# Two hybrid layers: convolution, gated recurrence, feed-forward, memory attention, chunked mLSTM

A Trainium2 kernel in raw Bass, and a series of changes to it. Each change is traced through the code, then its result is given.

Each engine has a `Queue` whose instructions are recorded first and played at the end; `op` and `dma` return a (semaphore, count) token, and every ordering between engines is a wait on such tokens, with 16 counts for each DMA. Matrix products run on the PE as three terms of hi and lo parts, into PSUM banks that `bank` hands out in turn. Weight blocks follow `plan`: a load into one of two `raw` halves, then a split into one of three slots that `weights` returns. The last stage walks eight chunks with `front` and `back`; for each pair of chunks `gate_heads` splits the gated heads, `multiply_out` writes the pair's rows into the two `x3` buffers on ACT, and `norm_rows` scales them in place on DVE and stores them to `out`. The next pair's copies into `x3` wait on `x3_read`, the token of the store that last read the buffer.

## The inputs

The reference program's inputs, by name, type and shape:

~~~text
x: float32 [1, 1024, 1024]
g_mix: float32 [1, 1024]
w_in: float32 [1, 1024, 7168]
b_in: float32 [1, 7168]
conv_a_w: float32 [1, 31, 1024]
conv_a_b: float32 [1, 1024]
ln_g: float32 [1, 1024]
ln_b: float32 [1, 1024]
w_a_out: float32 [1, 1024, 1024]
conv_b_w: float32 [1, 4, 1536]
conv_b_b: float32 [1, 1536]
w_rg_a: float32 [1, 16, 96, 96]
b_rg_a: float32 [1, 1536]
w_rg_x: float32 [1, 16, 96, 96]
b_rg_x: float32 [1, 1536]
lam: float32 [1, 1536]
w_b_out: float32 [1, 1536, 1024]
w_o: float32 [1, 1024, 1024]
g_mlp: float32 [1, 1024]
w_1: float32 [1, 1024, 4096]
w_2: float32 [1, 4096, 1024]
g_final: float32 [1024]
mem_2: float32 [1, 256, 1024]
norm_g_2: float32 [1, 1024]
w_in_2: float32 [1, 1024, 4616]
b_gates_2: float32 [1, 8]
conv_w_2: float32 [1, 4, 1024]
conv_b_2: float32 [1, 1024]
mlstm_norm_g_2: float32 [1, 512]
pool_w_2: float32 [1, 4, 128, 128]
pool_scale_2: float32 [1, 512]
mem_norm_g_2: float32 [1, 1024]
w_mem_kv_2: float32 [1, 1024, 1024]
w_out_2: float32 [1, 1536, 1024]
final_norm_g_2: float32 [1024]
~~~

## The kernel

This version passes the check below. Parts that the changes do not touch are left out, as marked.

~~~python
import concourse.bass as bass
from concourse import mybir
from contextlib import ExitStack
F32 = mybir.dt.float32
F32R = mybir.dt.float32r
ALU = mybir.AluOpType
ACT = mybir.ActivationFunctionType
P = 128
HALF = 512
KB = 1024
SEQ = 1024
D = 1024
D_RNN = 1536
HEADS, HEAD = 16, 96
TAPS_A, TAPS_B = 31, 4
LAG = 1
D_FF = 4096
EPS = 1e-6
LRU_C = 8.0
GROUP = 512
HD = 128
NH = GROUP // HD
TAPS_C = 4
N_MEM = 256
WINDOWS = (2, 4, 8, 16)
NT = SEQ // P
DT = D // P
BIG = 3.0e38
Z_VA, Z_GA, Z_XB, Z_GB, Z_SA, Z_SB = 0, D, 2 * D, 2 * D + D_RNN, 2 * D + 2 * D_RNN, 3 * D + 2 * D_RNN
Y_QK, Y_V, Y_O, Y_ZA = 0, 2 * GROUP, 3 * GROUP, 4 * GROUP
Y_G = 5 * GROUP
Y_U = Y_G + 2 * NH
Y_ZB, Y_QC, Y_ZC = Y_U + GROUP, Y_U + 2 * GROUP, Y_U + 3 * GROUP
PARAMS = [("g_mix", 8), ("b_in", 56), ("conv_a_b", 8), ("ln_g", 8), ("ln_b", 8), ("conv_b_b", 12),
# ... lines 35 to 37 left out
ROWS = sum(n for _, n in PARAMS)
assert ROWS == 4 * P
class Queue:
    def __init__(self, sem):
        self.sem, self.count, self.program = sem, 0, []
    def op(self, make, *waits, inc=True):
        self.program.append((list(flat(waits)), make, (self.sem, 1) if inc else None))
        self.count += inc
        return self.sem, self.count
    def dma(self, make, landing, *waits):
        landing.count += 16
        self.program.append((list(flat(waits)), make, (landing.sem, 16)))
        return landing.sem, landing.count
    def wait(self, *waits):
        self.program.append((list(flat(waits)), None, None))
# ... lines 53 to 65 left out
    def __init__(self, sem):
        self.sem, self.count = sem, 0
def flat(waits):
    for w in waits:
        if isinstance(w, list):
            yield from flat(w)
        elif w is not None:
            yield w
def build_program(nc, A, out, stop=None):
    ctx = ExitStack()
    with ctx:
        sem = lambda name: ctx.enter_context(nc.semaphore(name))
# ... lines 78 to 87 left out
        def sb(name, where, offset, shape, dt=F32):
            n = 4
            for s in shape[1:]:
                n *= s
            assert region[where] + offset + n <= ends[where], name
            return nc.alloc_sbuf_tensor_at(name, shape, dt, offset=region[where] + offset)
# ... lines 94 to 112 left out
        C = lambda name, j: par[:, offsets[name] + j:offsets[name] + j + 1]
        CH = lambda name, j: parh[:, offsets[name] + j:offsets[name] + j + 1]
        banks = [ctx.enter_context(nc.psum_tensor(f"bank{i}", [P, HALF], F32)) for i in range(8)]
        NB = 7
        free = [[] for _ in range(NB)]
        turn = [0]
        def bank():
            i = turn[0] % NB
            turn[0] += 1
            was = free[i]
            assert was is not None, "the bank's reader isn't known yet"
            free[i] = None
            return i, banks[i], was
# ... lines 126 to 136 left out
        def load(i):
            key, pieces, kt, cols, clear = plan[i]
            r, n = i % 2, kt * cols
            waits = [raw_free[r]]
            if clear:
                waits = [pool.op(lambda e: e.memset(raw[r][:], 0.0), waits)]
            view = raw[r][:, 0:n].rearrange("p (k c) -> p k c", k=kt)
            for where, src in pieces:
                got = sp.dma(lambda e, d=view[:, :, where[0]:where[1]], s=src: e.dma_start(d, s), raw_landed[r], waits)
            return got
        loads = {}
# ... lines 148 to 160 left out
        def weights(key):
            i = at_use[0]
            assert plan[i][0] == key, (plan[i][0], key)
            at_use[0] += 1
            for j in range(i, min(i + 3, len(plan))):
                if j not in ready:
                    if j >= 3 and split_free[j % 3] is None:
                        break
                    split(j)
            assert i in ready
            split_free[i % 3] = None
            return ready[i], i % 3
        def need(key, src, row0, kt, col0, cols):
            piece = src[row0:row0 + kt * P, col0:col0 + cols].rearrange("(k p) c -> p k c", p=P)
            plan.append((key, [((0, cols), piece)], kt, cols, False))
        def product(target, terms, waits, start=True, stop=True):
            last = len(terms) - 1
            done = None
            for n, (lh, ll, rh, rl, tokens) in enumerate(terms):
                for m, (l, r) in enumerate(((lh, rh), (lh, rl), (ll, rh))):
                    first, end = start and n == 0 and m == 0, n == last and m == 2
                    done = pe.op(lambda e, l=l, r=r, a=first, b=end and stop: e.matmul(target, l, r, start=a, stop=b,
                                                                                skip_group_check=True),
                                 waits if n == 0 and m == 0 else [], tokens if m == 0 else [], inc=end)
            return done
        def pair(name, where, offset, n, width=SEQ):
            return ([sb(f"{name}_hi{i}", where, offset + 8 * width * i, [P, width], F32R) for i in range(n)],
                    [sb(f"{name}_lo{i}", where, offset + 8 * width * i + 4 * width, [P, width], F32R) for i in range(n)])
        cut = lambda half: slice(half * HALF, (half + 1) * HALF)
        def split_value(hi, lo, value, waits, over=()):
            a = act.op(lambda e: e.activation(hi, value, ACT.Copy), waits, list(over))
            b = dve.op(lambda e: e.tensor_tensor(lo, value, hi.bitcast(F32), ALU.subtract), a, waits, list(over))
            return [a, b]
        def outputs(key, kt, cols, rhs, tokens, consume, k0=0):
# ... lines 195 to 231 left out
        def rstd_of(columns, inv_n, waits):
            v = stat[:, columns]
            t = dve.op(lambda e: e.tensor_scalar(v, v, inv_n, EPS, ALU.mult, ALU.add), waits)
            t = act.op(lambda e: e.activation(v, v, ACT.Sqrt), t)
            return dve.op(lambda e: e.reciprocal(v, v), t)
# ... lines 237 to 239 left out
        for t in range(NT):
# ... lines 241 to 243 left out
            normed.append(dve.op(lambda e, t=t: e.tensor_scalar(x_in[:, t, :], x_in[:, t, :], stat[:, t:t + 1], None,
                                                                ALU.mult), r))
        def evacuate_split(hi, lo, source, scale, waits):
            a = act.op(lambda e: e.activation(hi, source, ACT.Copy, scale=scale), waits)
            b = dve.op(lambda e: e.scalar_tensor_tensor(lo, source, scale, hi.bitcast(F32), ALU.mult, ALU.subtract), a, waits)
            return [a, b]
        for half in range(2):
# ... lines 251 to 262 left out
        NG, GT = D_RNN // (3 * P), 3
        def plan_xb(g):
            for t in range(GT):
                need(("xb", g, t), w_in, 0, DT, Z_XB + (g * GT + t) * P, P)
        def plan_gb(g):
            for t in range(GT):
                need(("gb", g, t), w_in, 0, DT, Z_GB + (g * GT + t) * P, P)
        def plan_a(names, j):
            for name, col in (("va", Z_VA), ("ga", Z_GA), ("sb", Z_SB), ("sa", Z_SA)):
                if name in names:
                    need((name, j), w_in, 0, DT, col + j * P, P)
# ... lines 274 to 293 left out
        FC = D_FF // D
# ... lines 295 to 303 left out
        G = [sb(f"gelu{t}", "g", o + 4096 * t, [P, SEQ]) for t in range(GT)]; o += 4096 * GT
        vg = pair("vg", "g", o, GT); o += 8192 * GT
        T1, T2, T3 = (sb(f"lru{i}", "g", o + 4096 * i, [P, SEQ]) for i in range(3)); o += 3 * 4096
        PAD_B = TAPS_B - 1
        PAIRS = [(0, 0), (1, 0), (0, 1), (1, 1), (2, 1), (1, 2), (2, 2)]
# ... lines 309 to 326 left out
        NR = D_RNN // P
# ... lines 328 to 352 left out
            def take(c, half, b, done, j=j, evac=evac):
                evac.append(act.op(lambda e: e.activation(xb_in[:, PAD_B + half * HALF:PAD_B + (half + 1) * HALF], b[:],
                                                          ACT.Identity, bias=C("b_in", Z_XB // P + j)), done, xb_read[0], got_par))
                return evac[-1]
# ... lines 357 to 371 left out
                def take(c, half, b, done, j=j, t=t, evac=evac):
                    evac.append(act.op(lambda e: e.activation(G[t][:, cut(half)], b[:], ACT.Identity,
                                                              bias=C("b_in", Z_GB // P + j)), done, G_read[t], got_par))
                    return evac[-1]
# ... lines 376 to 447 left out
        EDGE = [0, 4224 + 16 * 4096]
        uc = [sb(f"uc{j}", "g", 4224 + 4096 * j, [P, SEQ]) for j in range(DT)]
        sa = [sb(f"sa{j}", "g", 4224 + 4096 * (DT + j), [P, SEQ]) for j in range(DT)]
        PAD_A = TAPS_A - 1
# ... lines 452 to 467 left out
        def taps(n):
            while n and todo:
                try:
                    next(todo[0])
                    n -= 1
                except StopIteration:
                    todo.pop(0)
# ... lines 475 to 478 left out
            def take(c, half, b, done):
                u_half.append(act.op(lambda e: e.activation(u_in[n][:, PAD_A + half * HALF:PAD_A + (half + 1) * HALF], b[:], ACT.Identity,
                                     bias=CH("b_in", Z_VA // P + j), scale=0.5), done, u_read[n], got_parh))
                return u_half[-1]
            outputs(("va", j), DT, P, h, h_got, take)
            def take(c, half, b, done):
                t = act.op(lambda e: e.activation(uc[j][:, cut(half)], b[:], ACT.Tanh, bias=CH("b_in", Z_GA // P + j), scale=0.5),
                           done, over_uc[j], got_parh)
                at = u_in[n][:, PAD_A + half * HALF:PAD_A + (half + 1) * HALF]
                u_got.append(dve.op(lambda e: e.scalar_tensor_tensor(at, uc[j][:, cut(half)], 1.0, at, ALU.add, ALU.mult), t,
                                    u_half[half]))
                return t
# ... lines 491 to 493 left out
            def take(c, half, b, done):
                t = act.op(lambda e: e.activation(sa[j][:, cut(half)], b[:], ACT.Tanh, bias=CH("b_in", Z_SB // P + j), scale=0.5),
                           done, stage_b)
                m_got[j][half] = dve.op(lambda e: e.scalar_tensor_tensor(yb[j][:, cut(half)], sa[j][:, cut(half)], 1.0,
                                        yb[j][:, cut(half)], ALU.add, ALU.mult), t, yb_got[j][half])
                return t
            outputs(("sb", j), DT, P, h, h_got, take)
            taps(8)
            def take(c, half, b, done):
                sa_got[j][half] = act.op(lambda e: e.activation(sa[j][:, cut(half)], b[:], ACT.Tanh, bias=CH("b_in", Z_SA // P + j),
                                         scale=0.5), done, m_got[j][half])
                return sa_got[j][half]
# ... lines 506 to 539 left out
        def column_sums(tiles, got, rhs, width, col0=0):
            done = None
            for j in range(len(tiles)):
                for t in range(NT):
                    done = pe.op(lambda e, j=j, t=t: e.matmul(stat_bank[:, width * t:width * (t + 1)],
                                 tiles[j][:, t * P:(t + 1) * P], rhs(j), start=j == 0 and t == 0, stop=j == len(tiles) - 1,
                                 skip_group_check=True), got[j], stat_free[0] if j == 0 else [], inc=t == NT - 1)
            return done
        def spread(column, waits, half):
            i, b, was = bank()
            for q in range(4):
                t = half * 4 + q
                done = pe.op(lambda e, t=t, q=q: e.matmul(b[:, q * P:(q + 1) * P], stat[:, column + t:column + t + 1].broadcast_to([P, P]),
                             ident[:], start=True, stop=True), waits, was, inc=q == 3)
            return i, b, done
# ... lines 555 to 581 left out
        for half in range(2):
# ... lines 583 to 588 left out
            for j in range(DT + 1):
# ... lines 590 to 598 left out
                if j:
                    un_got[j - 1][half] = split_value(un[0][j - 1][:, cut(half)], un[1][j - 1][:, cut(half)], uc[j - 1][:, cut(half)],
                                                      [s_got[j - 1]], [h_last])
        mx = pair("mx", "g", 0, DT)
# ... lines 603 to 606 left out
            def take(c, half, b, done, j=j):
                s = dve.op(lambda e: e.scalar_tensor_tensor(sa[j][:, cut(half)], sa[j][:, cut(half)], 1.0, b[:], ALU.add, ALU.mult), done,
                           sa_got[j][half])
                s = dve.op(lambda e: e.tensor_tensor(yb[j][:, cut(half)], yb[j][:, cut(half)], sa[j][:, cut(half)], ALU.add), s,
                           m_got[j][half])
                gated.append(s)
                return s
# ... lines 614 to 620 left out
        xcols = [sb(f"xcols{n}", "g", 64 * KB + 2048 * n, [P, NT // 2, P]) for n in range(2)]
        l_xc = [landing(f"xc{n}") for n in range(2)]
        xc_read = [gated, gated]
        squares = [sb(f"squares{n}", "g", 68 * KB + 2048 * n, [P, HALF]) for n in range(2)]
        squares_read = [gated, gated]
        def half_squares(j, half, rhs, width, buffer, over, got):
            s = act.op(lambda e: e.activation(buffer[:], x1[j][:, cut(half)], ACT.Square), got, over)
            for q in range(NT // 2):
                t = half * NT // 2 + q
                done = pe.op(lambda e, t=t, q=q: e.matmul(stat_bank[:, width * t:width * (t + 1)], buffer[:, q * P:(q + 1) * P], rhs,
                             start=j == 0 and t == 0, stop=j == DT - 1, skip_group_check=True), s,
                             stat_free[0] if j == 0 else [], inc=q == NT // 2 - 1)
            return done
        h2 = pair("h2", "h", 0, DT)
        h2_got = [[None, None] for _ in range(DT)]
        for j in range(DT):
            (hi, lo, wgot), slot = weights(("wo", j))
            for half in range(2):
                n = half
                got = sp.dma(lambda e, n=n, j=j, half=half: e.dma_start(xcols[n][:], x_rows[:, half * 4:half * 4 + 4, j * P:(j + 1) * P]),
                             l_xc[n], xc_read[n], uc_done)
                i, b, was = bank()
                terms = [(hi[:, k, :], lo[:, k, :], mx[0][k][:, cut(half)], mx[1][k][:, cut(half)], mx_got[k][half])
                         for k in range(DT)]
                split_free[slot] = product(b[:], terms, [was, wgot], stop=False)
# ... lines 646 to 660 left out
        def temporary():
            n = turns[0] % len(tmp)
            turns[0] += 1
            return n, tmp[n], tmp_read[n]
        def find_factor():
# ... lines 666 to 671 left out
            for half in range(2):
                i, b, done = spread(0, r, half)
                factor_got[half] = act.op(lambda e, b=b, half=half: e.activation(factor[:, cut(half)], b[:], ACT.Copy), done, xc_read)
                free[i] = [factor_got[half]]
        def scaled(hl, got, source, source_got, column, gain, r, over):
            held = [spread(column, r, half) for half in range(2)]
            for half, (i, b, done) in enumerate(held):
                for j in range(DT):
                    if j % 4 == 0:
                        yield
                    n, tt, was = temporary()
                    z = dve.op(lambda e, j=j, tt=tt, b=b, half=half: e.scalar_tensor_tensor(tt[:], source[j][:, cut(half)], gain(j), b[:],
                               ALU.mult, ALU.mult), done, was, source_got[j][half])
                    got[j][half] = split_value(hl[0][j][:, cut(half)], hl[1][j][:, cut(half)], tt[:], [z], over)
                    tmp_read[n] = got[j][half]
                free[i] = [z]
# ... lines 688 to 695 left out
        NM = N_MEM // P
# ... lines 697 to 699 left out
        km = sb("km", "g", 0, [P, NH, N_MEM])
        vm = sb("vm", "g", 4 * KB, [P, NM, GROUP])
        l_mem = landing("mem")
        sqm = [sb(f"sqm{n}", "h", 32 * KB + 4096 * n, [P, SEQ]) for n in range(2)]
        sqm_read = [None, None]
        w_in2, w_kv, w_out2 = A["w_in_2"][0], A["w_mem_kv_2"][0], A["w_out_2"][0]
        for c in range(2 * GROUP // P):
            need(("kv", c), w_kv, 0, DT, c * P, P)
        gate_cols = lambda c: w_in2[:, c:c + NH].rearrange("(k p) c -> p k c", p=P)
        plan.append((("gates",), [((0, NH), gate_cols(Y_G)), ((32, 32 + NH), gate_cols(Y_G + NH))], DT, P, True))
        for g in range(NH):
            need(("u", g), w_in2, 0, DT, Y_U + g * P, P)
            need(("zb", g), w_in2, 0, DT, Y_ZB + g * P, P)
            need(("pw", g), A["pool_w_2"][0, g], 0, 1, 0, P)
        for c in range(4):
            need(("ob", c), w_out2, GROUP, NH, c * 2 * P, 2 * P)
        for g in range(NH):
            need(("qc", g), w_in2, 0, DT, Y_QC + g * P, P)
            need(("zc", g), w_in2, 0, DT, Y_ZC + g * P, P)
        for c in range(4):
            need(("oc", c), w_out2, 2 * GROUP, NH, c * 2 * P, 2 * P)
        for j in range(2 * NH):
            need(("qk", j), w_in2, 0, DT, Y_QK + j * P, P)
        for g in range(NH):
            need(("v", g), w_in2, 0, DT, Y_V + g * P, P)
        for g in range(NH):
            need(("o", g), w_in2, 0, DT, Y_O + g * P, P)
        for g in range(NH):
            need(("za", g), w_in2, 0, DT, Y_ZA + g * P, P)
        for c in range(3):
            need(("oa", c), w_out2, 0, NH, c * 2 * P, 2 * P)
        def stat_tile(j, n_last, rhs, width, buffer, over, got):
            s = act.op(lambda e: e.activation(buffer[:], x1[j][:], ACT.Square), got, over)
            for t in range(NT):
                done = pe.op(lambda e, t=t: e.matmul(stat_bank[:, width * t:width * (t + 1)], buffer[:, t * P:(t + 1) * P], rhs,
                             start=j == 0 and t == 0, stop=j == n_last, skip_group_check=True), s,
                             stat_free[0] if j == 0 else [], gf_got, inc=t == NT - 1)
            return done
        def inner(j, half, b, done):
            n, tt, was = temporary()
            z = dve.op(lambda e: e.scalar_tensor_tensor(tt[:], b[:], 0.0, factor[:, cut(half)], ALU.max, ALU.mult), done, was,
                       factor_got[half])
            z2 = act.op(lambda e: e.activation(tt[:], tt[:], ACT.Square), z)
            ff_got[j][half] = split_value(ff[0][j][:, cut(half)], ff[1][j][:, cut(half)], tt[:], [z2], [ff_read[0]])
            tmp_read[n] = ff_got[j][half]
            return z
        for f in range(FC):
            for j in range(DT):
                if (f, j) == (0, 0):
                    first, held = turn[0], []
                    outputs(("w1", f, j), DT, P, h2, h2_got, lambda c, half, b, done: held.append((half, b, done)))
                    find_factor()
                    for half, b, done in held:
                        free[(first + half) % NB] = [inner(j, half, b, done)]
                else:
                    h2_last = outputs(("w1", f, j), DT, P, h2, h2_got, lambda c, half, b, done, j=j: inner(j, half, b, done))
            if f == FC - 1:
                mem_got = sp.dma(lambda e: e.dma_start(mem_in[:], A["mem_2"][0].rearrange("(t p) d -> p t d", p=P)), l_mem, h2_last)
            for j in range(DT):
                def take(c, half, b, done, j=j):
                    x1_got[j][half] = dve.op(lambda e: e.tensor_tensor(x1[j][:, cut(half)], x1[j][:, cut(half)], b[:], ALU.add), done,
                                             x1_got[j][half])
                    return x1_got[j][half]
                last = outputs(("w2", f, j), DT, P, ff, ff_got, take)
                if f == FC - 1 and j:
                    sqm_read[(j - 1) % 2] = stat_tile(j - 1, DT - 1, GF2[:, j - 1, :], 2, sqm[(j - 1) % 2], [sqm_read[(j - 1) % 2], h2_last],
                                                      x1_got[j - 1])
                if f == FC - 1 and j in (1, 2):
                    t = j - 1
                    s = act.op(lambda e, t=t: e.activation(mem_sq[:], mem_in[:, t, :], ACT.Square, accum_out=stat[:, 16 + t:17 + t]),
# ... lines 770 to 775 left out
        if stop == "first":
            l_out = landing("out")
            for j in range(DT):
                fin = sp.dma(lambda e, j=j: e.dma_start(out[j], x1[j][:]), l_out, x1_got[j])
            sp.wait(fin)
            finish(nc, ctx, pe, act, dve, pool, sp)
            return
        tmp[:] = [sb(f"tmp_2_{n}", "g", 64 * KB + 2048 * n, [P, HALF]) for n in range(4)]
# ... lines 784 to 810 left out
        for c in range(2 * NH):
            if c >= NH:
# ... lines 813 to 815 left out
                next(scaling, None)
            (hi, lo, wgot), slot = weights(("kv", c))
            i, b, was = bank()
            if c < NH:
                terms = [(hi[:, k, :], lo[:, k, :], mn[0][k][:], mn[1][k][:], mn_got[k]) for k in range(DT)]
                split_free[slot] = done = product(b[:, 0:N_MEM], terms, [was, wgot])
                km_got[c] = act.op(lambda e, c=c, b=b: e.activation(km[:, c, :], b[:, 0:N_MEM], ACT.Copy), done, ff_last)
                free[i] = [km_got[c]]
            else:
                for q in range(NM):
                    terms = [(mn[0][k][:, q * P:(q + 1) * P], mn[1][k][:, q * P:(q + 1) * P], hi[:, k, :], lo[:, k, :], mn_got[k])
                             for k in range(DT)]
                    split_free[slot] = done = product(b[:, q * P:(q + 1) * P], terms, [was, wgot])
# ... lines 829 to 841 left out
        bias = small[:, 80:82]
        l_bias = landing("bias")
        bias_got = sp.dma(lambda e: e.dma_start(bias[0:NH, 0:1], A["b_gates_2"][:, 0:NH].rearrange("l n -> n l")), l_bias)
        bias_got = sp.dma(lambda e: e.dma_start(bias[32:32 + NH, 0:1], A["b_gates_2"][:, NH:2 * NH].rearrange("l n -> n l")), l_bias)
        gate_evac = []
        def take(c, half, b, done):
            a = act.op(lambda e: e.activation(row[0][0:NH, cut(half)], b[0:NH, :], ACT.Identity, bias=bias[0:NH, 0:1]), done, bias_got,
                       ff_last)
            f = act.op(lambda e: e.activation(row[1][32:32 + NH, cut(half)], b[32:32 + NH, :], ACT.Identity, bias=bias[32:32 + NH, 0:1]),
                       done, bias_got)
            gate_evac.extend([a, f])
            return [a, f]
        outputs(("gates",), DT, P, h3, h3_got, take)
        R = lambda n: row[n][0:NH, :]
# ... lines 856 to 875 left out
        rows_dram = nc.dram_tensor("rows_dram", (2, NH, SEQ), F32).ap()
        mp_dram = nc.dram_tensor("mp_dram", (NH, NT), F32).ap()
        sz_dram = nc.dram_tensor("sz_dram", (NH, P, SEQ), F32).ap()
        l_rowout, l_mb, l_nb, l_mp = landing("rowout"), landing("mb"), landing("nb"), landing("mp")
        rows_out = [sp.dma(lambda e: e.dma_start(rows_dram[0], R(1)), l_rowout, m_row),
                    sp.dma(lambda e: e.dma_start(rows_dram[1], R(4)), l_rowout, nb_row),
                    sp.dma(lambda e: e.dma_start(mp_dram, mp4), l_rowout, m_row)][-1]
        mp_got = sp.dma(lambda e: e.dma_start(mprev[:].rearrange("p (h c) -> p h c", h=NH), mp_dram.partition_broadcast(P)), l_mp, rows_out)
        def silu2(dst, b, done, over, scratch, scratch_read):
            t = act.op(lambda e: e.activation(scratch, b, ACT.Tanh, scale=0.5), done, scratch_read)
            return dve.op(lambda e: e.scalar_tensor_tensor(dst, scratch, 1.0, b, ALU.add, ALU.mult), t, over)
        def add_outputs(key, hl, got):
            for c4 in range(4):
                def take(c, half, b, done, c4=c4):
                    j = c4 * 2 + c
                    y1_got[j][half] = dve.op(lambda e: e.tensor_tensor(y1[j][:, cut(half)], y1[j][:, cut(half)], b[:], ALU.add), done,
                                             y1_got[j][half])
                    return y1_got[j][half]
                last = outputs((key, c4), NH, 2 * P, hl, got, take)
            return last
        PAD_U = 16
# ... lines 897 to 906 left out
            def take(c, half, b, done):
                evac.append(act.op(lambda e: e.activation(uw[0][:, PAD_U + half * HALF:PAD_U + (half + 1) * HALF], b[:], ACT.Copy), done,
                                   uw_read))
                return evac[-1]
# ... lines 911 to 933 left out
            def take(c, half, b, done):
                n, tt, was = temporary()
                t = silu2(zb[:, cut(half)], b[:], done, zb_read, tt[:], was)
                tmp_read[n] = t
                zb_got.append(t)
                return t
# ... lines 940 to 964 left out
        SCALE = float(HD) ** -0.5
        qc_read = zc_read = pt_read = [uw_read, zb_read]
        pr_read, pr_got = [[uw_read, zb_read]] * (NT // 2), [None] * (NT // 2)
        for g in range(NH):
            q_got = []
            def take(c, half, b, done):
                q_got.append(act.op(lambda e: e.activation(qc[:, cut(half)], b[:], ACT.Copy), done, qc_read))
                return q_got[-1]
# ... lines 973 to 993 left out
            def take(c, half, b, done):
                n, tt, was = temporary()
                zc_got.append(silu2(zc[:, cut(half)], b[:], done, zc_read, tt[:], was))
                tmp_read[n] = zc_got[-1]
                return zc_got[-1]
# ... lines 999 to 1010 left out
            for half in range(2):
# ... lines 1012 to 1019 left out
                zc_read.append(t)
                yc_got[g][half] = split_value(yc[0][g][:, cut(half)], yc[1][g][:, cut(half)], tt[:], [t], [yp_last])
                tmp_read[n] = yc_got[g][half]
            pt_read = done
# ... lines 1024 to 1030 left out
        PAD_C = TAPS_C - 1
        work_read = [[dve.op(lambda e, n=n: e.memset(work[n][:, 0:PAD_C], 0.0), before)] for n in range(2)]
        q_got, k_got = [None] * NH, [None] * NH
        for j in range(2 * NH):
            dst = (q_all if j < NH else k_all)[:, j % NH, :]
            evac, w0 = [], work[0]
            def take(c, half, b, done, w0=w0):
                evac.append(act.op(lambda e: e.activation(w0[:, PAD_C + half * HALF:PAD_C + (half + 1) * HALF], b[:], ACT.Copy), done,
                                   work_read[0]))
                return evac[-1]
            outputs(("qk", j), DT, P, h3, h3_got, take)
            t = evac
            for m in range(TAPS_C):
# ... lines 1044 to 1046 left out
                else:
                    t = dve.op(lambda e, w=w, s=s, dst=dst: e.scalar_tensor_tensor(dst, s, w, dst, ALU.mult, ALU.add), t)
            work_read[0] = [t]
            s = act.op(lambda e, dst=dst: e.activation(work[1][:, PAD_C:PAD_C + SEQ], dst, ACT.Tanh), t, work_read[1])
            t = dve.op(lambda e, dst=dst: e.scalar_tensor_tensor(dst, work[1][:, PAD_C:PAD_C + SEQ], 1.0, dst, ALU.add, ALU.mult), s)
            work_read[1] = [t]
            if j >= NH:
                t = dve.op(lambda e, dst=dst: e.tensor_scalar(dst, dst, SCALE, None, ALU.mult), t)
            (q_got if j < NH else k_got)[j % NH] = t
        v_got = []
        for g in range(NH):
            w0, evac, n = work[g % 2], [], g % 2
            def take(c, half, b, done, w0=w0):
                evac.append(act.op(lambda e: e.activation(w0[:, cut(half)], b[:], ACT.Copy), done, work_read[n]))
                return evac[-1]
            outputs(("v", g), DT, P, h3, h3_got, take)
            for half in range(2):
# ... lines 1064 to 1069 left out
                free[i] = [v_got[-1]]
            work_read[n] = [done]
        o_got = []
        for g in range(NH):
            def take(c, half, b, done):
                o_got.append(act.op(lambda e, g=g: e.activation(o_all[:, g, cut(half)], b[:], ACT.Tanh, scale=0.5), done, before))
                return o_got[-1]
            outputs(("o", g), DT, P, h3, h3_got, take)
        l_sz, l_szin = landing("sz"), landing("szin")
        sz_out = None
        for g in range(NH):
            w0, n, parts = work[g % 2], g % 2, []
            def take(c, half, b, done, w0=w0):
                t = act.op(lambda e: e.activation(w0[:, cut(half)], b[:], ACT.Tanh, scale=0.5), done, work_read[n])
                parts.append(dve.op(lambda e: e.scalar_tensor_tensor(w0[:, cut(half)], w0[:, cut(half)], 1.0, b[:], ALU.add, ALU.mult), t))
                return parts[-1]
            h3_last = outputs(("za", g), DT, P, h3, h3_got, take)
            sz_out = sp.dma(lambda e, g=g, w0=w0: e.dma_start(sz_dram[g], w0[:, 0:SEQ]), l_sz, parts)
            work_read[n] = [sz_out]
        NP, PAIR = NT // 2, 2 * P
        both = lambda p: slice(p * PAIR, (p + 1) * PAIR)
        mb = sb("mb", "h", 0, [P, NH, SEQ])
        nb = sb("nb", "h", 16 * KB, [P, NH, SEQ])
        mb_got, nb_got, wa_got = [], [], []
        for p in range(NP):
            mb_got.append(sp.dma(lambda e, p=p: e.dma_start(mb[:, :, both(p)], rows_dram[0, :, both(p)].partition_broadcast(P)),
                                 landing(f"mb{p}"), h3_last, rows_out))
            nb_got.append(sp.dma(lambda e, p=p: e.dma_start(nb[:, :, both(p)], rows_dram[1, :, both(p)].partition_broadcast(P)),
                                 landing(f"nb{p}"), h3_last, rows_out))
        o = 32 * KB
        buf = {}
        for name in ("dec", "qa", "pts", "kts"):
            for n in range(2):
                buf[name, n] = sb(f"{name}{n}", "h", o, [P, NH, P]); o += 2048
        dens = sb("dens", "h", o, [P, NH, P]); o += 2048
        sqs = sb("sqs", "h", o, [P, NH, P]); o += 2048
        ones_sq = sb("ones_sq", "h", o, [P, P]); o += 512
        mean_sq = sb("mean_sq", "h", o, [P, P]); o += 512
        x3 = [sb(f"x3_{n}", "h", o + 4096 * n, [P, D]) for n in range(2)]
        state = sb("state", "g", 64 * KB, [P, NH, P])
        nstate = sb("nstate", "g", 66 * KB, [P, 8])
        grow = sb("grow", "g", 66 * KB + 64, [P, D])
        sz = sb("sz", "g", 16 * KB, [P, NH, SEQ])
        ya_hi = sb("ya_hi", "g", 32 * KB, [P, NP, NH, PAIR], F32R)
        ya_lo = sb("ya_lo", "g", 0, [P, NH, SEQ], F32R)
        ones_got = dve.op(lambda e: e.memset(ones_sq[:], 1.0), h3_last)
        mean_got = dve.op(lambda e: e.memset(mean_sq[:], 1.0 / HD), h3_last)
        last_blocks = [weights(("oa", c))[0] for c in range(3)]
        last_raw = sb("last_raw", "h", o, [P, NH, PAIR])
        last_hi, last_lo = (sb(f"last_{n}", "raw", 4096 * m, [P, NH, PAIR], F32R) for m, n in enumerate(("hi", "lo")))
        late = {}
        def late_loads():
            t = sp.dma(lambda e: e.dma_start(last_raw[:], w_out2[0:GROUP, 3 * PAIR:4 * PAIR].rearrange("(k p) c -> p k c", p=P)),
                       landing("last_raw"), h3_last)
            late["gain"] = sp.dma(lambda e: e.dma_start(grow[:], A["final_norm_g_2"].partition_broadcast(P)), landing("grow"), sz_out,
                                  work_read)
            t = split_value(last_hi[:], last_lo[:], last_raw[:], [t], raw_free)
            last_blocks.append((last_hi, last_lo, t))
            x3_read[:] = t, t
        xc_view = xcol[:].rearrange("p (c h) -> p h c", h=NH)
        w_view, a_view = wcol[:].rearrange("p (h c) -> p h c", h=NH), acol[:].rearrange("p (h c) -> p h c", h=NH)
        mp_view = mprev[:].rearrange("p (h c) -> p h c", h=NH)
        flat2 = lambda t: t[:].rearrange("p h t -> p (h t)")
        read = {k: [] for k in buf}
        dens_read, sqs_read = [None], [None]
        state_got, state_read = [[]], [sz_out, work_read]
        ready_front, v2_got, sn_got, keys_read, values_read = [None] * NT, [None] * NT, [None] * NT, [None] * NT, [None] * NT
        def front(c):
            n, p, tok = c % 2, c // 2, slice(c * P, (c + 1) * P)
            mbc = mb[:, :, tok]
            dec, qa, pts, kts = (buf[name, n] for name in ("dec", "qa", "pts", "kts"))
            if c % 2 == 0:
                cs, ends = slice(c, c + 2), mb[:, :, c * P + P - 1:(c + 2) * P:P]
                t = dve.op(lambda e: e.tensor_tensor(w_view[:, :, cs], xc_view[:, :, cs], ends, ALU.subtract), mb_got[p], xcol_got)
                w = act.op(lambda e: e.activation(w_view[:, :, cs], w_view[:, :, cs], ACT.Exp), t)
                t = dve.op(lambda e: e.tensor_tensor(a_view[:, :, cs], mp_view[:, :, cs], ends, ALU.subtract), mb_got[p], mp_got)
                wa_got.append([w, act.op(lambda e: e.activation(a_view[:, :, cs], a_view[:, :, cs], ACT.Exp), t)])
            t = dve.op(lambda e: e.tensor_tensor(dec[:], mask[:].unsqueeze(1).broadcast_to([P, NH, P]), mbc, ALU.subtract),
                       mask_got, mb_got[p], read["dec", n])
            for g in range(NH):
                dec_got = act.op(lambda e, g=g: e.activation(dec[:, g, :], dec[:, g, :], ACT.Exp, bias=xcol[:, c * NH + g:c * NH + g + 1]),
                                 t, xcol_got)
            i, b, was = bank()
# ... lines 1153 to 1173 left out
        def back(c):
# ... lines 1175 to 1204 left out
            read["kts", n] = [done]
            values_read[c] = done
            updates = []
            for g in range(NH):
# ... lines 1209 to 1212 left out
                    col = acol[:, g * NT + c:g * NT + c + 1]
                    updates.append(dve.op(lambda e, g=g, col=col: e.scalar_tensor_tensor(state[:, g, :], state[:, g, :], col,
                                   b3[:, g * P:(g + 1) * P], ALU.mult, ALU.add), done, wa_got[p], state_got[0]))
                    updates.append(dve.op(lambda e, g=g, col=col: e.scalar_tensor_tensor(nstate[:, g:g + 1], nstate[:, g:g + 1], col,
                                   stat_bank[:, g:g + 1], ALU.mult, ALU.add), done, wa_got[p], state_got[0]))
            free[i] = [updates]
            state_got[0] = updates
            stat_free[0] = [updates]
            t = act.op(lambda e: e.activation(dens[:], nb[:, :, tok], ACT.Exp), nb_got[p], dens_read[0])
            s = act.op(lambda e: e.activation(sqs[:], o_view, ACT.Square), sn, sqs_read[0])
            a = act.op(lambda e: e.activation(b2[:], b2[:], ACT.Abs), den_done)
            t = dve.op(lambda e: e.tensor_tensor(flat2(dens), b2[:], flat2(dens), ALU.max), t, a)
            free[den_i] = [t]
            t = act.op(lambda e: e.activation(dens[:], dens[:], ACT.Square, scale=2.0 * EPS ** 0.5), t)
            i, b4, was = bank()
            done = pe.op(lambda e: e.matmul(b4[:], mean_sq[:], flat2(sqs), start=True, stop=True), was, s, mean_got)
            sqs_read[0] = done
            v2 = dve.op(lambda e: e.tensor_tensor(q_all[:, :, tok], b4[:].rearrange("p (h t) -> p h t", h=NH), dens[:], ALU.add), done, t,
                        keys_read[c], qa_got)
            free[i] = [v2]
            dens_read[0] = v2
            v2_got[c], sn_got[c] = v2, sn
        l_out = landing("out")
        out_rows = out.rearrange("b (t p) d -> p (b t) d", p=P)
        sz_got, sums_got, x3_read, stores = [None] * NP, [None] * NT, [None, None], []
        part = small[:, 120:120 + 2 * NT].rearrange("p (t c) -> p t c", c=2)
        l_szs = [l_szin] + [landing(f"szin{p}") for p in range(1, NP)]
        def gate_load(p):
            sz_got[p] = sp.dma(lambda e: e.dma_start(sz[:, :, both(p)], sz_dram[:, :, both(p)].rearrange("h p t -> p h t")), l_szs[p],
                               sz_out, keys_read[2 * p], keys_read[2 * p + 1])
        def norm_rows(p):
            v = stat[:, 2 * p:2 * p + 2]
            t = dve.op(lambda e: e.tensor_tensor(v, part[:, 2 * p:2 * p + 2, 0], part[:, 2 * p:2 * p + 2, 1], ALU.add), sums_got[2 * p],
                       sums_got[2 * p + 1])
            r = rstd_of(slice(2 * p, 2 * p + 2), 1.0 / D, t)
            for t in (2 * p, 2 * p + 1):
                z = dve.op(lambda e, t=t: e.scalar_tensor_tensor(x3[t % 2][:], x3[t % 2][:], stat[:, t:t + 1], grow[:], ALU.mult,
                                                                 ALU.mult), r, late["gain"])
                stores.append(sp.dma(lambda e, t=t: e.dma_start(out_rows[:, t, :], x3[t % 2][:]), l_outs[t % 2], z))
                x3_read[t % 2] = stores[-1]
        l_outs = [l_out, landing("out1")]
        def gate_heads(p):
            ov, hi, lo = o_all[:, :, both(p)], ya_hi[:, p, :, :], ya_lo[:, :, both(p)]
            qv = q_all[:, :, both(p)]
            t = act.op(lambda e: e.activation(qv, qv, ACT.Sqrt), v2_got[2 * p:2 * p + 2])
            t = dve.op(lambda e: e.reciprocal(qv, qv), t)
            for g in range(NH):
                t = dve.op(lambda e, g=g: e.scalar_tensor_tensor(ov[:, g, :], ov[:, g, :], CH("mlstm_norm_g_2", g), qv[:, g, :], ALU.mult,
                                                                 ALU.mult), t, sn_got[2 * p:2 * p + 2])
            t = dve.op(lambda e: e.tensor_tensor(ov, ov, sz[:, :, both(p)], ALU.mult), t, sz_got[p])
            return split_value(hi, lo, ov, [t], [values_read[2 * p:2 * p + 2]])
        def multiply_out(p, ya_got):
            hi = ya_hi[:, p, :, :]
            for t in (2 * p, 2 * p + 1):
                half, tok, own = t // 4, slice(t * P, (t + 1) * P), slice((t % 2) * P, (t % 2 + 1) * P)
                row_got = []
                for m in range(2):
                    i, b, was = bank()
                    for c in (2 * m, 2 * m + 1):
                        whi_c, wlo_c, w_got = last_blocks[c]
                        terms = [(hi[:, g, own], ya_lo[:, g, tok], whi_c[:, g, :], wlo_c[:, g, :], ya_got) for g in range(NH)]
                        product(b[:, (c % 2) * PAIR:(c % 2 + 1) * PAIR], terms, [was, w_got],
                                start=c % 2 == 0, stop=False)
                    for q in range(4):
                        j = 4 * m + q
                        done = pe.op(lambda e, q=q, j=j, b=b, tok=tok: e.matmul(b[:, q * P:(q + 1) * P], y1[j][:, tok], ident[:],
                                     start=False, stop=q == 3, skip_group_check=True), y1_got[j][half], inc=q == 3)
                    a = act.op(lambda e, b=b, m=m, t=t: e.activation(x3[t % 2][:, m * HALF:(m + 1) * HALF], b[:], ACT.Copy), done,
                               x3_read[t % 2])
                    a = act.op(lambda e, b=b, m=m, t=t: e.activation(b[:], b[:], ACT.Square, accum_out=part[:, t, m:m + 1]), a)
                    row_got.append(a)
                    free[i] = [a]
                sums_got[t] = row_got
        front(0)
        for c in range(NT):
            if c + 1 < NT:
                front(c + 1)
                if c % 2 == 0:
                    gate_load(c // 2)
            back(c)
            if c == 0:
                late_loads()
            if c % 2 == 1:
                if c >= 3:
                    norm_rows(c // 2 - 1)
                heads = gate_heads(c // 2)
                waiting = (c // 2, heads)
            elif c >= 2:
                multiply_out(*waiting)
        multiply_out(*waiting)
        norm_rows(NP - 1)
        sp.wait(stores[-2:])
        finish(nc, ctx, pe, act, dve, pool, sp)
def finish(nc, ctx, pe, act, dve, pool, sp):
    block = ctx.enter_context(nc.Block())
    block.sync(lambda e: sp.play(e))
    block.tensor(lambda e: pe.play(e))
    block.scalar(lambda e: act.play(e))
    block.vector(lambda e: dve.play(e))
    block.gpsimd(lambda e: pool.play(e))
def kernel(**inputs):
    import numpy as np
    import concourse.bacc as bacc
    from concourse.bass_utils import run_bass_kernel_spmd
    nc = bacc.Bacc("TRN2", target_bir_lowering=False, num_devices=1)
    arrays, A = {}, {}
    tokens = np.arange(P)
    rcnt = np.ones((P, 16 * NH), np.float32)
    for g, w in enumerate(WINDOWS):
        rcnt[:, 16 * g:16 * g + w] = w / np.arange(1, w + 1, dtype=np.float32)
    constants = {"ident": np.eye(P, dtype=np.float32),
                 "mask": np.where(tokens[:, None] <= tokens[None, :], 0.0, -1.0e30).astype(np.float32),
                 "rcnt": rcnt}
    for name, a in [*inputs.items(), *constants.items()]:
        a = np.ascontiguousarray(a)
        arrays[f"in_{name}"] = a
        A[name] = nc.dram_tensor(f"in_{name}", a.shape, mybir.dt.from_np(a.dtype), kind="ExternalInput").ap()
    out = nc.dram_tensor("out_0", (1, SEQ, D), F32, kind="ExternalOutput").ap()
# ... lines 1331 to 1334 left out
~~~

## The check

Each version is built for the chip and then run in the instruction-level simulator with its race detector on. The run must end, and the outputs must be finite and agree with the reference within bounds. A version can fail by a data race (a PSUM bank conflict among them), a semaphore race, a deadlock, NaN or inf, wrong values, a read of memory that it has not written, or a refusal by the build. The simulator fills memory that was never written with NaN and refuses most reads of bytes that still belong to an earlier tile.

## Change 1, to the kernel above

This one passes the check and is taken as given; some later changes start from it.

~~~diff
--- before.py
+++ after.py
@@ -726,7 +726,7 @@
             need(("o", g), w_in2, 0, DT, Y_O + g * P, P)
         for g in range(NH):
             need(("za", g), w_in2, 0, DT, Y_ZA + g * P, P)
-        for c in range(3):
+        for c in range(4):
             need(("oa", c), w_out2, 0, NH, c * 2 * P, 2 * P)
         def stat_tile(j, n_last, rhs, width, buffer, over, got):
             s = act.op(lambda e: e.activation(buffer[:], x1[j][:], ACT.Square), got, over)
@@ -1114,18 +1114,16 @@
         ya_lo = sb("ya_lo", "g", 0, [P, NH, SEQ], F32R)
         ones_got = dve.op(lambda e: e.memset(ones_sq[:], 1.0), h3_last)
         mean_got = dve.op(lambda e: e.memset(mean_sq[:], 1.0 / HD), h3_last)
+        l_grow = landing("grow")
+        grow_got = sp.dma(lambda e: e.dma_start(grow[:], A["final_norm_g_2"].partition_broadcast(P)), l_grow, sz_out, work_read)
         last_blocks = [weights(("oa", c))[0] for c in range(3)]
         last_raw = sb("last_raw", "h", o, [P, NH, PAIR])
         last_hi, last_lo = (sb(f"last_{n}", "raw", 4096 * m, [P, NH, PAIR], F32R) for m, n in enumerate(("hi", "lo")))
-        late = {}
-        def late_loads():
-            t = sp.dma(lambda e: e.dma_start(last_raw[:], w_out2[0:GROUP, 3 * PAIR:4 * PAIR].rearrange("(k p) c -> p k c", p=P)),
-                       landing("last_raw"), h3_last)
-            late["gain"] = sp.dma(lambda e: e.dma_start(grow[:], A["final_norm_g_2"].partition_broadcast(P)), landing("grow"), sz_out,
-                                  work_read)
-            t = split_value(last_hi[:], last_lo[:], last_raw[:], [t], raw_free)
-            last_blocks.append((last_hi, last_lo, t))
-            x3_read[:] = t, t
+        t = sp.dma(lambda e: e.dma_start(last_raw[:], w_out2[0:GROUP, 3 * PAIR:4 * PAIR].rearrange("(k p) c -> p k c", p=P)),
+                   landing("last_raw"), h3_last)
+        t = split_value(last_hi[:], last_lo[:], last_raw[:], [t], raw_free)
+        last_blocks.append((last_hi, last_lo, t))
+        last_split = t
         xc_view = xcol[:].rearrange("p (c h) -> p h c", h=NH)
         w_view, a_view = wcol[:].rearrange("p (h c) -> p h c", h=NH), acol[:].rearrange("p (h c) -> p h c", h=NH)
         mp_view = mprev[:].rearrange("p (h c) -> p h c", h=NH)
@@ -1247,11 +1245,11 @@
             r = rstd_of(slice(2 * p, 2 * p + 2), 1.0 / D, t)
             for t in (2 * p, 2 * p + 1):
                 z = dve.op(lambda e, t=t: e.scalar_tensor_tensor(x3[t % 2][:], x3[t % 2][:], stat[:, t:t + 1], grow[:], ALU.mult,
-                                                                 ALU.mult), r, late["gain"])
+                                                                 ALU.mult), r, grow_got)
                 stores.append(sp.dma(lambda e, t=t: e.dma_start(out_rows[:, t, :], x3[t % 2][:]), l_outs[t % 2], z))
                 x3_read[t % 2] = stores[-1]
         l_outs = [l_out, landing("out1")]
-        def gate_heads(p):
+        def rows_of(p):
             ov, hi, lo = o_all[:, :, both(p)], ya_hi[:, p, :, :], ya_lo[:, :, both(p)]
             qv = q_all[:, :, both(p)]
             t = act.op(lambda e: e.activation(qv, qv, ACT.Sqrt), v2_got[2 * p:2 * p + 2])
@@ -1260,9 +1258,7 @@
                 t = dve.op(lambda e, g=g: e.scalar_tensor_tensor(ov[:, g, :], ov[:, g, :], CH("mlstm_norm_g_2", g), qv[:, g, :], ALU.mult,
                                                                  ALU.mult), t, sn_got[2 * p:2 * p + 2])
             t = dve.op(lambda e: e.tensor_tensor(ov, ov, sz[:, :, both(p)], ALU.mult), t, sz_got[p])
-            return split_value(hi, lo, ov, [t], [values_read[2 * p:2 * p + 2]])
-        def multiply_out(p, ya_got):
-            hi = ya_hi[:, p, :, :]
+            ya_got = split_value(hi, lo, ov, [t], [values_read[2 * p:2 * p + 2]])
             for t in (2 * p, 2 * p + 1):
                 half, tok, own = t // 4, slice(t * P, (t + 1) * P), slice((t % 2) * P, (t % 2 + 1) * P)
                 row_got = []
@@ -1290,16 +1286,12 @@
                 if c % 2 == 0:
                     gate_load(c // 2)
             back(c)
-            if c == 0:
-                late_loads()
-            if c % 2 == 1:
-                if c >= 3:
-                    norm_rows(c // 2 - 1)
-                heads = gate_heads(c // 2)
-                waiting = (c // 2, heads)
-            elif c >= 2:
-                multiply_out(*waiting)
-        multiply_out(*waiting)
+            if c % 2 == 0 and c >= 2:
+                if c >= 4:
+                    norm_rows(c // 2 - 2)
+                rows_of(c // 2 - 1)
+        norm_rows(NP - 2)
+        rows_of(NP - 1)
         norm_rows(NP - 1)
         sp.wait(stores[-2:])
         finish(nc, ctx, pe, act, dve, pool, sp)
~~~

## Change 2, to the kernel above

~~~diff
--- before.py
+++ after.py
@@ -1293,12 +1293,13 @@
             if c == 0:
                 late_loads()
             if c % 2 == 1:
-                if c >= 3:
-                    norm_rows(c // 2 - 1)
+                if c >= 5:
+                    norm_rows(c // 2 - 2)
                 heads = gate_heads(c // 2)
                 waiting = (c // 2, heads)
             elif c >= 2:
                 multiply_out(*waiting)
+        norm_rows(NP - 2)
         multiply_out(*waiting)
         norm_rows(NP - 1)
         sp.wait(stores[-2:])
~~~

The change runs norm_rows inside the loop one pair later, from c of 5 on, and adds norm_rows(NP - 2) before the last multiply_out. Two things are to be checked: whether x3 still holds pair p's rows when norm_rows(p) scales and stores them, and whether norm_rows runs once for every pair from 0 to NP - 1.

`multiply_out` fills both `x3` buffers for pairs 0, 1 and 2 at c of 2, 4 and 6, while `norm_rows(c // 2 - 2)` now runs at c of 5 for pair 0 and at c of 7 for pair 1. The copies at c of 4 wait on `x3_read`, which still holds the `t, t` of `late_loads`, so they replace pair 0's rows before anything scaled them. `norm_rows(0)` then scales pair 1's rows, and `norm_rows(1)` scales pair 2's.

The calls themselves count once each: pairs 0 and 1 in the loop, 2 at the added line, 3 at the end. Between `norm_rows(1)` and `norm_rows(2)`, though, no `multiply_out` stands, and the write of `x3` in `norm_rows` waits on `r` and `late["gain"]` only. On `l_out` the store of t of 0 counts to 16 and that of t of 2 to 32. Pair 2's `r` leads through `sums_got[4]` to the ACT copy at c of 6, which waited on 16.

So DVE writes `x3[0]` for t of 4 with no wait for the store of t of 2. That data race is met before the misplaced rows are compared.

Verdict: it fails with a data race.

Result: the version failed with a data race.

~~~text
RaceCondition: Single-core race (core 0)
WRITE(x3_0_317) without proper synchronization with prior op READ(x3_0_317) that updates landed_out to 32, but this WRITE only waited on landed_out >= 16. The prior op is SDMA packets on HWDGE queue of SP (qSPDynamicHW) engines 0,1,2,3,4,5,6,7,8,9,10,11,12,13,14,15 (#369 on engine 0).
Prior Instruction I-1164 :  SP DMACopy wait:S[dve_done]>=1641 out=[dt.float32@out_0_set+262144:[[1024, 128], [1, 1024]]] in=[dt.float32@x3_0_317_set:[[1024, 128], [1, 1024]]] queue=qSPDynamicHW mode=Copy oob_is_err=True cce_op=AluOpType.bypass single_packet=False ant_dge_precooked=True  update:S[landed_out]+=16
[cut]
~~~

## Change 3, on top of change 1

~~~diff
--- before.py
+++ after.py
@@ -1232,7 +1232,7 @@
             v2_got[c], sn_got[c] = v2, sn
         l_out = landing("out")
         out_rows = out.rearrange("b (t p) d -> p (b t) d", p=P)
-        sz_got, sums_got, x3_read, stores = [None] * NP, [None] * NT, [None, None], []
+        sz_got, sums_got, x3_read, stores = [None] * NP, [None] * NT, [last_split, last_split], []
         part = small[:, 120:120 + 2 * NT].rearrange("p (t c) -> p t c", c=2)
         l_szs = [l_szin] + [landing(f"szin{p}") for p in range(1, NP)]
         def gate_load(p):
@@ -1258,7 +1258,9 @@
                 t = dve.op(lambda e, g=g: e.scalar_tensor_tensor(ov[:, g, :], ov[:, g, :], CH("mlstm_norm_g_2", g), qv[:, g, :], ALU.mult,
                                                                  ALU.mult), t, sn_got[2 * p:2 * p + 2])
             t = dve.op(lambda e: e.tensor_tensor(ov, ov, sz[:, :, both(p)], ALU.mult), t, sz_got[p])
-            ya_got = split_value(hi, lo, ov, [t], [values_read[2 * p:2 * p + 2]])
+            return split_value(hi, lo, ov, [t], [values_read[2 * p:2 * p + 2]])
+        def multiply_out(p, ya_got):
+            hi = ya_hi[:, p, :, :]
             for t in (2 * p, 2 * p + 1):
                 half, tok, own = t // 4, slice(t * P, (t + 1) * P), slice((t % 2) * P, (t % 2 + 1) * P)
                 row_got = []
~~~

The change starts x3_read at last_split and divides rows_of in two, returning the split from rows_of and putting the output products in multiply_out. Two things are to be checked: whether x3, part and sums_got are filled for each pair before norm_rows uses them, and whether all loads into raw are finished with before last_hi and last_lo are written there.

The copy into `x3[t % 2]`, the `accum_out=part[:, t, m:m + 1]` and `sums_got[t] = row_got` all stand in the loop over t, which the diff moves into the body of `multiply_out`. `rows_of` now ends at `return split_value(hi, lo, ov, [t], [values_read[2 * p:2 * p + 2]])`. The last stage calls `rows_of` at c of 2, 4 and 6 and once more after the loop, drops what it returns, and holds no call of `multiply_out`.

At c of 4 `norm_rows(0)` comes before `rows_of(1)`. `sums_got[0]` and `sums_got[1]` are None, which `flat` drops, so its first DVE instruction has no wait. It adds `part[:, 0:2, 0]` and `part[:, 0:2, 1]`, columns 120 to 123 of `small`, and the line that fills them was never issued. The read takes unwritten memory. The scaling of `x3`, which holds no rows either, would come after it.

The writes of `last_hi` and `last_lo` wait on both entries of `raw_free`, and the products that read them are in `multiply_out`, so that region feeds nothing here.

Verdict: it reads memory that it has not written, or goes out of bounds.

Result: the version read memory that it had not written, or went out of bounds.

~~~text
RuntimeError: Attempt to read data for sbuf tensor small_56 (id: 13) accessed memory that's uninitialized
~~~

## Change 4, on top of change 1

This one passes the check and is taken as given; a later change starts from it.

~~~diff
--- before.py
+++ after.py
@@ -1232,7 +1232,7 @@
             v2_got[c], sn_got[c] = v2, sn
         l_out = landing("out")
         out_rows = out.rearrange("b (t p) d -> p (b t) d", p=P)
-        sz_got, sums_got, x3_read, stores = [None] * NP, [None] * NT, [None, None], []
+        sz_got, sums_got, x3_read, stores = [None] * NP, [None] * NT, [last_split, last_split], []
         part = small[:, 120:120 + 2 * NT].rearrange("p (t c) -> p t c", c=2)
         l_szs = [l_szin] + [landing(f"szin{p}") for p in range(1, NP)]
         def gate_load(p):
~~~

## Change 5, on top of change 4

~~~diff
--- before.py
+++ after.py
@@ -726,7 +726,7 @@
             need(("o", g), w_in2, 0, DT, Y_O + g * P, P)
         for g in range(NH):
             need(("za", g), w_in2, 0, DT, Y_ZA + g * P, P)
-        for c in range(4):
+        for c in range(3):
             need(("oa", c), w_out2, 0, NH, c * 2 * P, 2 * P)
         def stat_tile(j, n_last, rhs, width, buffer, over, got):
             s = act.op(lambda e: e.activation(buffer[:], x1[j][:], ACT.Square), got, over)
~~~

The change plans three "oa" blocks instead of four, leaving the fourth to the separate load through last_raw. Two things are to be checked: whether the waits on raw_free cover every load into raw before last_hi and last_lo are written there, and whether last_blocks holds all four column blocks, in order, when rows_of multiplies by them.

With three `need(("oa", c), ...)` calls, the plan ends at block 2. The three `weights(("oa", c))` calls bring `at_use[0]` to `len(plan)`, the look-ahead stops at `min(i + 3, len(plan))`, and `load` takes its block from `plan[i]`; `assert i in ready` holds every block to a split. No load into `raw` is left without one. `load` takes `raw_free[r]` as its leave to overwrite `raw[r]`, and `split_value(last_hi[:], last_lo[:], last_raw[:], [t], raw_free)` passes both entries to the ACT copy and the DVE subtraction. Both writes therefore follow the last reads of both halves, which needed landed data.

The comprehension puts blocks 0, 1 and 2 in `last_blocks`, which start at columns 0, 256 and 512 of `w_out2`. Their slots `i % 3` are distinct, and no `weights` call remains to refill one. The append adds columns `3 * PAIR:4 * PAIR`, 768 to 1023, over the same rows and in the same `[P, NH, PAIR]` shape.

`rows_of` takes `last_blocks[c]` for c in `(2 * m, 2 * m + 1)` and hands `w_got` to `product`, so the PE waits for each block and meets all four in order.

Verdict: it passes the check.

Result: the version passed the check.

## Change 6, to the kernel above

~~~diff
--- before.py
+++ after.py
@@ -1293,8 +1293,8 @@
             if c == 0:
                 late_loads()
             if c % 2 == 1:
-                if c >= 3:
-                    norm_rows(c // 2 - 1)
+                if c >= 5:
+                    norm_rows(c // 2 - 2)
                 heads = gate_heads(c // 2)
                 waiting = (c // 2, heads)
             elif c >= 2:
~~~

The change makes the loop's norm_rows calls start at c of 5 and take pair c // 2 - 2 instead of c // 2 - 1. Two things are to be checked: whether x3 still holds pair p's rows when norm_rows(p) reads them, and whether every pair from 0 to NP - 1 is normalised and stored to out before the end.

`multiply_out` writes the two `x3` buffers at c of 2 for pair 0 and at c of 4 for pair 1, while the first `norm_rows` is now at c of 5, for pair 0. The copies at c of 4 wait on the `t, t` of `late_loads`, since no store exists yet, and replace pair 0's rows. The `reciprocal` in `rstd_of` waits for a `Sqrt` that stands behind those copies on ACT, whose queue is strict FIFO by the Trainium skill's page "PSUM — Partial Sum Buffer". The scaling is thus ordered, but it takes pair 1's rows with pair 0's factors. At c of 7 `norm_rows(1)` takes pair 2's rows likewise.

The calls that remain are pair 0 at c of 5, pair 1 at c of 7 and `norm_rows(NP - 1)` for pair 3. Pair 2, which is t of 4 and 5, has none, and `dma_start(out_rows[:, t, :], x3[t % 2][:])` stands in `norm_rows` alone.

Two of the eight row tiles of `out` are never written. The simulator fills such memory with NaN, so a quarter of the output is not finite; the rows stored for pairs 0 and 1 are wrong besides.

Verdict: it produces NaN or inf.

Result: the version produced NaN or inf.

~~~text
output 0 (1, 1024, 1024): relative error nan (under 2e-2 is asked for); farthest at (0, 512, 0): nan for 1.1487839221954346; 262144 of 1048576 elements are not finite
~~~
